# A change to a kernel

A Trainium2 kernel in Tile for eight cores. Each change is traced through the code before it is run; then its result is given, and at the end why.

## The inputs

From the reference program:

~~~python
D_MODEL = 2048
BATCH = 1
SEQ = 512
DEPTH = 1
CHUNK = 64
CONV_WIDTH = D_MODEL
CONV_K = 3
SSM_WIDTH = D_MODEL // 2
SSM_GROUP = 16
SSM_GROUPS = SSM_WIDTH // SSM_GROUP
SSM_STATE = 64
DT_MIN = 0.001
DT_MAX = 0.1
RMS_EPS = 1e-6
_SIZES = (CONV_WIDTH, CONV_WIDTH, CONV_WIDTH, CONV_WIDTH,
          SSM_WIDTH, SSM_WIDTH,
          D_MODEL, D_MODEL)
N_IN = int(sum(_SIZES))
SPLITS = tuple(int(s) for s in np.cumsum(_SIZES)[:-1])
kernel_name = "hybrid_conv_s5_gated_encoder"
_drawn_inputs = setup_float32
def setup_float32(seed: int = 0) -> dict:
    key = jax.random.key(0)
    ks = jax.random.split(key, 20)
    f32 = jnp.float32
    n = lambda k, shape, s: jax.random.normal(k, shape, f32) * s
    res_scale = 1.0 / math.sqrt(2.0 * DEPTH)
    G, P, c = SSM_GROUPS, SSM_STATE, SSM_GROUP
    a_im_base = math.pi * jnp.arange(P, dtype=f32)
    return {
        "x": n(ks[0], (BATCH, SEQ, D_MODEL), 1.0),
        "norm_g": 1.0 + n(ks[1], (DEPTH, D_MODEL), 0.02),
        "w_in": n(ks[2], (DEPTH, D_MODEL, N_IN), D_MODEL ** -0.5),
        "conv_w": n(ks[3], (DEPTH, CONV_K, CONV_WIDTH), CONV_K ** -0.5),
        "w_out_a": n(ks[4], (DEPTH, CONV_WIDTH, D_MODEL), CONV_WIDTH ** -0.5),
        "a_re": -0.5 + n(ks[5], (DEPTH, G, P), 0.01),
        "a_im": a_im_base + n(ks[6], (DEPTH, G, P), 0.01),
        "log_dt": jax.random.uniform(ks[7], (DEPTH, G), f32,
                                     math.log(DT_MIN), math.log(DT_MAX)),
        "b_re": n(ks[8], (DEPTH, G, P, c), (2.0 * c) ** -0.5),
        "b_im": n(ks[9], (DEPTH, G, P, c), (2.0 * c) ** -0.5),
        "c_re": n(ks[10], (DEPTH, G, c, P), (2.0 * P) ** -0.5),
        "c_im": n(ks[11], (DEPTH, G, c, P), (2.0 * P) ** -0.5),
        "d_skip": n(ks[12], (DEPTH, G, c), 1.0),
        "w_glu": n(ks[13], (DEPTH, SSM_WIDTH, SSM_WIDTH), SSM_WIDTH ** -0.5),
        "b_glu": n(ks[14], (DEPTH, SSM_WIDTH), 0.02),
        "w_out_b": n(ks[15], (DEPTH, SSM_WIDTH, D_MODEL), SSM_WIDTH ** -0.5),
        "w_o": n(ks[16], (DEPTH, D_MODEL, D_MODEL), D_MODEL ** -0.5 * res_scale),
        "final_g": 1.0 + n(ks[17], (D_MODEL,), 0.02),
    }
def setup_float32(seed=0):
    import zlib
    import numpy as np
    out = dict(_drawn_inputs(seed))
    spreads = {}
    factors = {'norm_g': 5.742,
     'a_re': 64.0,
     'a_im': 64.0,
     'log_dt': 64.0,
     'b_re': 64.0,
     'b_im': 64.0,
     'c_re': 64.0,
     'c_im': 64.0,
     'b_glu': 200.0,
     'final_g': 22.465,
     'd_skip': 4.719,
     'w_glu': 6.535,
     'w_out_b': 4.125}
    for name, (base, spread) in spreads.items():
        noise = np.random.default_rng([zlib.crc32(name.encode()), seed]).standard_normal(out[name].shape)
        drawn = base * np.exp(spread * noise) if base else spread * noise
        out[name] = __import__('jax').numpy.asarray(drawn.astype(out[name].dtype))
    for name, factor in factors.items():
        out[name] = (out[name] * factor).astype(out[name].dtype)
    return out
def setup_inputs():
    return {k: jnp.asarray(v).astype(jnp.bfloat16) for k, v in setup_float32(0).items()}
~~~

## The kernel

This version passes the check below.

~~~python
import math
import concourse.bass as bass
from concourse import mybir
from concourse.masks import make_identity
from concourse.replica_groups import CoreAddress, get_dma_mask_from_physical, logical_to_physical_core_id
BF = mybir.dt.bfloat16
F32 = mybir.dt.float32
ALU = mybir.AluOpType
ACT = mybir.ActivationFunctionType
PSUM = bass.MemoryType.PSUM
ALL = ("core_a", "core_b", "hbm")
GROUPS = [list(range(8))]
MAGIC = 12582912.0
TWO_PI = 6.2831849
EPS = 1e-6
def input_shard_spec():
    return {
        "conv_w": (None, None, ALL),
        "w_out_a": (None, None, ALL),
        "a_re": (None, ALL, None),
        "a_im": (None, ALL, None),
        "log_dt": (None, ALL),
        "b_re": (None, ALL, None, None),
        "b_im": (None, ALL, None, None),
        "c_re": (None, ALL, None, None),
        "c_im": (None, ALL, None, None),
        "d_skip": (None, ALL, None),
        "w_glu": (None, None, ALL),
        "b_glu": (None, ALL),
        "w_out_b": (None, None, ALL),
    }
def kernel(tc, ins, outs):
    nc = tc.nc
    V, S, P, T = nc.vector, nc.scalar, nc.gpsimd, nc.tensor
    with (
        tc.tile_pool(name="sb", bufs=1) as sb,
        tc.tile_pool(name="wk", bufs=2) as wk,
        tc.tile_pool(name="w8", bufs=7) as w8,
        tc.tile_pool(name="mm", bufs=5, space=PSUM) as mm,
        tc.tile_pool(name="aux", bufs=3, space=PSUM) as aux,
    ):
        ybAll = sb.tile([128, 8, 512], BF, name="ybAll")
        yb2All = sb.tile([128, 8, 512], BF, name="yb2All")
        yaAll = sb.tile([128, 2, 8, 512], BF, name="yaAll")
        MA = [sb.tile([128, 8, 64], BF, name=f"MA{h}") for h in range(2)]
        G = [ybAll, yb2All]
        shared = [ybAll[:], yb2All[:], yaAll[:], MA[0][:], MA[1][:]]
        E = mybir.EngineType
        with (
            tc.collective(replica_groups=GROUPS, shared_outs=shared, sems=8) as cc,
            tc.manual_schedule(engines={E.PE, E.Activation, E.DVE, E.Pool, E.SP}),
        ):
            x = ins["x"][0]
            xv = x.rearrange("(j t) d -> j t d", t=4)
            w_in = ins["w_in"][0].rearrange("(k p) n -> p k n", p=128)
            rows = sb.tile([36, 128], BF, name="rows")
            ldt = sb.tile([36, 2], BF, name="ldt")
            xin2 = [w8.tile([128, 4, 1024], BF, name="wseg") for _ in range(2)]
            xT = sb.tile([128, 16, 512], BF, name="xT")
            wv = w8.tile([128, 16, 256], BF, name="wseg")
            wcg = w8.tile([128, 16, 256], BF, name="wseg")
            wuz = w8.tile([128, 16, 256], BF, name="wseg")
            wu, wz = wuz[:].rearrange("p (a k) n -> p a (k n)", a=2)[:, 0].rearrange("p (k n) -> p k n", n=128), \
                wuz[:].rearrange("p (a k) n -> p a (k n)", a=2)[:, 1].rearrange("p (k n) -> p k n", n=128)
            V.memset(rows[:], 0.0)
            S.dma_start(out=rows[0:16, :], in_=ins["norm_g"][0].rearrange("(k p) -> k p", p=128))
            def load_x(c):
                nc.sync.dma_start(out=xin2[c // 4][:, :, (c % 4) * 256:(c % 4 + 1) * 256], in_=xv[:, :, c * 256:(c + 1) * 256])
            load_x(0)
            load_x(1)
            pid = nc.sync.partition_id()
            def load_a(c):
                ks = slice(c * 4, (c + 1) * 4)
                nc.sync.dma_start(out=wu[:, ks, :], in_=w_in[:, ks, bass.ds(pid * 128 + 8192, 128)])
                nc.sync.dma_start(out=wv[:, ks, :], in_=w_in[:, ks, bass.ds(pid * 256, 256)])
                nc.sync.dma_start(out=wcg[:, ks, :], in_=w_in[:, ks, bass.ds(pid * 256 + 4096, 256)])
            for c in range(4):
                load_a(c)
                if c < 3:
                    load_x(2 * c + 2)
                    load_x(2 * c + 3)
            wrm = wk.tile([128, 512], BF, name="wrm", bufs=1)
            V.memset(wrm[:], 0.0)
            pw_ = mm.tile([128, 512], F32, name="mt")
            for _ in range(8):
                T.matmul(pw_[:], lhsT=wrm[:, 0:128], rhs=wrm[:], start=True, stop=True)
            idf = sb.tile([128, 128], F32, name="idf")
            make_identity(nc, idf[:])
            idb = sb.tile([128, 128], BF, name="idb")
            V.tensor_copy(out=idb[:], in_=idf[:])
            P.dma_start(out=ldt[32:36, :], in_=ins["log_dt"][0].rearrange("(a b) -> a b", b=2))
            P.dma_start(out=rows[16:20, :], in_=ins["a_re"][0].rearrange("(a b) p -> a (b p)", b=2))
            P.dma_start(out=rows[20:24, :], in_=ins["a_im"][0].rearrange("(a b) p -> a (b p)", b=2))
            P.dma_start(out=rows[24:30, :], in_=ins["conv_w"][0].rearrange("k (i p) -> (k i) p", p=128))
            P.dma_start(out=rows[30:31, :], in_=ins["b_glu"][:, :])
            P.dma_start(out=rows[31:32, :], in_=ins["d_skip"].rearrange("o g c -> o (g c)"))
            Bn = sb.tile([128, 2, 4, 16], BF, name="Bn")
            Cn = sb.tile([128, 2, 2, 64], BF, name="Cn")
            for r, nm in enumerate(("re", "im")):
                P.dma_start(out=Cn[:, r, 0, :], in_=ins["c_" + nm][0].rearrange("g c p -> (g c) p"))
            for r, nm in enumerate(("re", "im")):
                P.dma_start(out=Bn[:, r], in_=ins["b_" + nm][0].rearrange("(a b) p c -> (b p) a c", b=2))
            jot = sb.tile([128, 128], F32, name="jot")
            P.iota(jot[:], pattern=[[1, 128]], base=0, channel_multiplier=0,
                   allow_small_or_imprecise_dtypes=True)
            Btz = sb.tile([128, 2, 4, 4, 2, 16], BF, name="Btz")
            P.memset(Btz[:], 0.0)
            CLb = sb.tile([128, 2, 4, 5, 2, 16], BF, name="CLb")
            P.memset(CLb[:], 0.0)
            D = sb.tile([128, 4, 4, 32], BF, name="D")
            P.memset(D[:], 0.0)
            SR = sb.tile([128, 4, 129], BF, name="SR")
            SI = sb.tile([128, 4, 129], BF, name="SI")
            P.memset(SR[:, :, 0:1], 0.0)
            P.memset(SI[:, :, 0:1], 0.0)
            def load_seg(off):
                t = w8.tile([128, 16, 256], BF, name="wseg")
                nc.sync.dma_start(out=t[:], in_=w_in[:, :, bass.ds(pid * 256 + off, 256)])
                return t
            wbg = load_seg(2048)
            nc.sync.dma_start(out=wz[:], in_=w_in[:, :, bass.ds(pid * 128 + 9216, 128)])
            wza = load_seg(6144)
            wglu = sb.tile([128, 8, 128], BF, name="wglu")
            nc.sync.dma_start(out=wglu[:], in_=ins["w_glu"][0].rearrange("(s p) e -> p s e", p=128))
            png = aux.tile([128, 128], BF, name="ax")
            T.transpose(png[:, 0:16], rows[0:16, :], idb[0:16, 0:16])
            ng = sb.tile([128, 16], F32, name="ng")
            V.tensor_copy(out=ng[:], in_=png[:, 0:16])
            onesf = sb.tile([128, 128], F32, name="onesf")
            V.memset(onesf[:], 1.0)
            mh = sb.tile([128, 4], F32, name="mh")
            V.memset(mh[:], -0.5)
            hpi = sb.tile([128, 1], F32, name="hpi")
            V.memset(hpi[:], TWO_PI / 4)
            sel = sb.tile([128, 128], F32, name="sel")
            for a in range(4):
                pr = slice(a * 32, (a + 1) * 32)
                V.tensor_copy(out=sel[pr, :].rearrange("p (b c) -> p b c", b=4),
                              in_=idf[pr, pr].unsqueeze(1).to_broadcast([32, 4, 32]))
            gm = sb.tile([128, 4], F32, name="gm")
            V.memset(gm[:], 0.0)
            for a in range(4):
                V.memset(gm[a * 32:(a + 1) * 32, a:a + 1], 1.0)
            def t4(name):
                return sb.tile([128, 4], F32, name=name)
            prm = sb.tile([128, 36], F32, name="prm")
            are, aim, ldc = prm[:, 16:20], prm[:, 20:24], prm[:, 32:36]
            cwc = lambda tap, i: prm[:, 24 + 2 * tap + i:25 + 2 * tap + i]
            dt, xr, th, nn, f1, f4 = (t4(n) for n in ("dt", "xr", "th", "nn", "f1", "f4"))
            den, fre, fim, tmp4, pr_ = (t4(n) for n in ("den", "fre", "fim", "tmp4", "pr_"))
            xt = sb.tile([128, 4, 5], F32, name="xt")
            ph5 = sb.tile([128, 4, 5], F32, name="ph5")
            sn5 = sb.tile([128, 4, 5], F32, name="sn5")
            cs5 = sb.tile([128, 4, 5], F32, name="cs5")
            sinj = sb.tile([128, 4, 128], F32, name="sinj")
            cosj = sb.tile([128, 4, 128], F32, name="cosj")
            D0 = sb.tile([128, 4, 128], F32, name="D0")
            bgl = sb.tile([128, 1], F32, name="bgl")
            Bb = sb.tile([128, 2, 4, 16], F32, name="Bb")
            BT = sb.tile([128, 2, 4, 128], BF, name="BT")
            Cz = sb.tile([128, 2, 4, 16], F32, name="Cz")
            dg32 = sb.tile([128, 4, 32], F32, name="dg32")
            rbU = sb.tile([128, 128], F32, name="rbU")
            fl = lambda t: t[:].rearrange("p a b -> p (a b)")
            def s_params():
                V.tensor_copy(out=rows[32:36, :].rearrange("a (b p) -> a b p", b=2),
                              in_=ldt[32:36, :].unsqueeze(2).to_broadcast([4, 2, 64]))
                ppr = aux.tile([128, 128], BF, name="ax")
                T.transpose(ppr[:, 0:36], rows[:], idb[0:36, 0:36])
                V.tensor_copy(out=prm[:, 16:36], in_=ppr[:, 16:36])
                V.tensor_scalar(out=bgl[:], in0=prm[:, 30:31], scalar1=0.5, scalar2=None, op0=ALU.mult)
                V.tensor_scalar(out=gm[:], in0=gm[:], scalar1=prm[:, 31:32], scalar2=None, op0=ALU.mult)
            def s_dskip():
                pd = aux.tile([128, 4], F32, name="ax")
                T.matmul(pd[:], lhsT=sel[:], rhs=gm[:], start=True, stop=True)
                V.tensor_tensor(out=dg32[:], in0=sel[:, 0:32].unsqueeze(1).to_broadcast([128, 4, 32]),
                                in1=pd[:].unsqueeze(2).to_broadcast([128, 4, 32]), op=ALU.mult)
                V.tensor_tensor(out=den[:], in0=are, in1=are, op=ALU.mult)
                V.tensor_tensor(out=tmp4[:], in0=aim, in1=aim, op=ALU.mult)
                V.tensor_tensor(out=den[:], in0=den[:], in1=tmp4[:], op=ALU.add)
                V.reciprocal(out=den[:], in_=den[:])
            def turns(ph, n_):
                V.tensor_scalar(out=n_, in0=ph, scalar1=MAGIC, scalar2=None, op0=ALU.add)
                V.tensor_scalar(out=n_, in0=n_, scalar1=MAGIC, scalar2=None, op0=ALU.subtract)
                V.tensor_tensor(out=ph, in0=ph, in1=n_, op=ALU.subtract)
                V.scalar_tensor_tensor(out=n_, in0=ph, scalar=-1.0, in1=ph, op0=ALU.mult, op1=ALU.max)
            def s_exp():
                S.activation(dt[:], ldc, ACT.Exp)
            def s_phase():
                V.tensor_tensor(out=xr[:], in0=are, in1=dt[:], op=ALU.mult)
                V.tensor_tensor(out=xt[:], in0=xr[:].unsqueeze(2).to_broadcast([128, 4, 5]),
                                in1=jot[:, 0:5].unsqueeze(1).to_broadcast([128, 4, 5]), op=ALU.mult)
                V.tensor_tensor(out=th[:], in0=aim, in1=dt[:], op=ALU.mult)
                C1 = 6.28125
                C2 = 2.0 * math.pi - C1
                V.tensor_scalar(out=nn[:], in0=th[:], scalar1=1.0 / (2.0 * math.pi), scalar2=MAGIC, op0=ALU.mult, op1=ALU.add)
                V.tensor_scalar(out=nn[:], in0=nn[:], scalar1=MAGIC, scalar2=None, op0=ALU.subtract)
                V.scalar_tensor_tensor(out=f1[:], in0=nn[:], scalar=-C1, in1=th[:], op0=ALU.mult, op1=ALU.add)
                V.scalar_tensor_tensor(out=f1[:], in0=nn[:], scalar=-C2, in1=f1[:], op0=ALU.mult, op1=ALU.add)
                V.tensor_scalar(out=f1[:], in0=f1[:], scalar1=1.0 / (2.0 * math.pi), scalar2=None, op0=ALU.mult)
            a5 = sb.tile([128, 4, 5], F32, name="a5")
            def s_pow():
                S.activation(xt[:], xt[:], ACT.Exp)
                V.tensor_tensor(out=ph5[:], in0=f1[:].unsqueeze(2).to_broadcast([128, 4, 5]),
                                in1=jot[:, 0:5].unsqueeze(1).to_broadcast([128, 4, 5]), op=ALU.mult)
                turns(ph5[:], a5[:])
                V.tensor_scalar(out=nn[:], in0=f1[:], scalar1=4.0, scalar2=MAGIC, op0=ALU.mult, op1=ALU.add)
                V.tensor_scalar(out=nn[:], in0=nn[:], scalar1=MAGIC, scalar2=None, op0=ALU.subtract)
                V.scalar_tensor_tensor(out=f4[:], in0=f1[:], scalar=4.0, in1=nn[:], op0=ALU.mult, op1=ALU.subtract)
            def s_sin5():
                S.activation(sn5[:], ph5[:], ACT.Sin, scale=TWO_PI)
                S.activation(cs5[:], a5[:], ACT.Sin, scale=-TWO_PI, bias=hpi[:])
            phj = wk.tile([128, 4, 128], F32, name="f", bufs=5)
            aj = wk.tile([128, 4, 128], F32, name="f", bufs=5)
            def s_tab1():
                P.tensor_copy(out=D0[:], in_=xt[:, :, 4:5].to_broadcast([128, 4, 128]))
                P.memset(D0[:, :, 0:1], 0.0)
                V.tensor_tensor(out=phj[:], in0=f4[:].unsqueeze(2).to_broadcast([128, 4, 128]),
                                in1=jot[:].unsqueeze(1).to_broadcast([128, 4, 128]), op=ALU.mult)
                V.tensor_scalar(out=aj[:], in0=phj[:], scalar1=MAGIC, scalar2=None, op0=ALU.add)
            def s_tab2():
                V.tensor_scalar(out=aj[:], in0=aj[:], scalar1=MAGIC, scalar2=None, op0=ALU.subtract)
                V.tensor_tensor(out=phj[:], in0=phj[:], in1=aj[:], op=ALU.subtract)
                V.scalar_tensor_tensor(out=aj[:], in0=phj[:], scalar=-1.0, in1=phj[:], op0=ALU.mult, op1=ALU.max)
            def s_sinj():
                S.activation(sinj[:], phj[:], ACT.Sin, scale=TWO_PI)
                S.activation(cosj[:], aj[:], ACT.Sin, scale=-TWO_PI, bias=hpi[:])
                dmy = wk.tile([128, 1], F32, name="dmy")
                S.activation(dmy[:], hpi[:], ACT.Gelu_apprx_tanh)
            def s_ratio():
                V.tensor_tensor(out=cs5[:], in0=cs5[:], in1=xt[:], op=ALU.mult)
                V.tensor_tensor(out=sn5[:], in0=sn5[:], in1=xt[:], op=ALU.mult)
                pi_ = sn5[:, :, 1]
                V.tensor_scalar(out=pr_[:], in0=cs5[:, :, 1], scalar1=1.0, scalar2=None, op0=ALU.subtract)
                V.tensor_tensor(out=fre[:], in0=pr_[:], in1=are, op=ALU.mult)
                V.tensor_tensor(out=tmp4[:], in0=pi_, in1=aim, op=ALU.mult)
                V.tensor_tensor(out=fre[:], in0=fre[:], in1=tmp4[:], op=ALU.add)
                V.tensor_tensor(out=fre[:], in0=fre[:], in1=den[:], op=ALU.mult)
                V.tensor_tensor(out=fim[:], in0=pi_, in1=are, op=ALU.mult)
                V.tensor_tensor(out=tmp4[:], in0=pr_[:], in1=aim, op=ALU.mult)
                V.tensor_tensor(out=fim[:], in0=fim[:], in1=tmp4[:], op=ALU.subtract)
                V.tensor_tensor(out=fim[:], in0=fim[:], in1=den[:], op=ALU.mult)
            def cmul(eng, tag, shape, ar, ai, br, bi, outs_, conj=False):
                n = 1
                for d in shape[1:]:
                    n *= d
                dims = "abc"[:len(shape) - 1]
                pat = f"p ({' '.join(dims)}) -> p {' '.join(dims)}"
                kw = {d: s for d, s in zip(dims[:-1], shape[1:-1])}
                tv = []
                for q in range(2):
                    t_ = wk.tile([128, n], F32, name=f"cm{tag}{q}", bufs=1)
                    tv.append(t_[:].rearrange(pat, **kw))
                eng.tensor_tensor(out=tv[0], in0=ar, in1=br, op=ALU.mult)
                eng.tensor_tensor(out=tv[1], in0=ai, in1=bi, op=ALU.mult)
                for ps, o_re, _ in outs_:
                    eng.tensor_tensor(out=o_re, in0=tv[0][ps], in1=tv[1][ps], op=ALU.add if conj else ALU.subtract)
                eng.tensor_tensor(out=tv[0], in0=ar, in1=bi, op=ALU.mult)
                eng.tensor_tensor(out=tv[1], in0=ai, in1=br, op=ALU.mult)
                for ps, _, o_im in outs_:
                    eng.tensor_tensor(out=o_im, in0=tv[0][ps], in1=tv[1][ps], op=ALU.subtract if conj else ALU.add)
            HALF = [slice(0, 64), slice(64, 128)]
            def s_bb():
                bc16 = lambda ap: ap.unsqueeze(2).to_broadcast([128, 4, 16])
                cmul(V, "a", [128, 4, 16], bc16(fre[:]), bc16(fim[:]), Bn[:, 0], Bn[:, 1],
                     [(slice(0, 128), Bb[:, 0], Bb[:, 1])])
            def s_b():
                pw = lambda t: t[:, :, 0:4][:, :, ::-1].unsqueeze(3).to_broadcast([128, 4, 4, 16])
                bb = lambda r: Bb[:, r].unsqueeze(2).to_broadcast([128, 4, 4, 16])
                cmul(V, "b", [128, 4, 4, 16], pw(cs5), pw(sn5), bb(0), bb(1),
                     [(HALF[b], Btz[HALF[b], 0, :, :, b, :], Btz[HALF[b], 1, :, :, b, :]) for b in range(2)])
            def s_bt(r):
                pbt = aux.tile([128, 512], BF, name="ax")
                for gp in range(4):
                    T.transpose(pbt[:, gp * 128:(gp + 1) * 128],
                                Btz[:, r, gp].rearrange("p a b c -> p (a b c)"), idb[:])
                if r == 0:
                    V.tensor_copy(out=BT[:, r].rearrange("p a b -> p (a b)"), in_=pbt[:])
                else:
                    S.copy(out=BT[:, r].rearrange("p a b -> p (a b)"), in_=pbt[:])
            def s_ct():
                V.tensor_copy(out=Cn[:, :, 1, :], in_=Cn[:, :, 0, :])
                for r in range(2):
                    pct = aux.tile([128, 128], BF, name="ax")
                    T.transpose(pct[:], Cn[:, r].rearrange("p d c -> p (d c)"), idb[:])
                    pcv = pct[:].rearrange("p (a b c) -> p a b c", a=4, b=2)
                    for b in range(2):
                        V.tensor_scalar(out=Cz[HALF[b], r], in0=pcv[HALF[b], :, b, :],
                                        scalar1=-1.0 if r else 1.0, scalar2=None, op0=ALU.mult)
            def s_c():
                pw = lambda t: t[:].unsqueeze(3).to_broadcast([128, 4, 5, 16])
                cc_ = lambda r: Cz[:, r].unsqueeze(2).to_broadcast([128, 4, 5, 16])
                cmul(P, "c", [128, 4, 5, 16], pw(cs5), pw(sn5), cc_(0), cc_(1),
                     [(HALF[b], CLb[HALF[b], 0, :, :, b, :], CLb[HALF[b], 1, :, :, b, :]) for b in range(2)], conj=True)
            def s_taps():
                pk = aux.tile([128, 4, 4, 32], F32, name="ax")
                for gp in range(4):
                    for r in range(2):
                        for s_ in range(4):
                            T.matmul(pk[s_ * 32:(s_ + 1) * 32, gp].rearrange("p t c -> p (t c)"),
                                     lhsT=Btz[:, r, gp, 3].rearrange("p b c -> p (b c)"),
                                     rhs=CLb[:, r, gp, 0:4].rearrange("p t b c -> p (t b c)"),
                                     start=r == 0, stop=r == 1, tile_position=(0, s_ * 32))
                V.tensor_tensor(out=pk[:, :, 0, :], in0=pk[:, :, 0, :], in1=dg32[:], op=ALU.add)
                for s_ in range(4):
                    pr = slice(s_ * 32, (s_ + 1) * 32)
                    if s_ < 2:
                        S.copy(out=D[pr, :, s_:4, :], in_=pk[pr, :, 0:4 - s_, :])
                    else:
                        V.tensor_copy(out=D[pr, :, s_:4, :], in_=pk[pr, :, 0:4 - s_, :])
            ssq = sb.tile([128, 2, 4], F32, name="ssq")
            rst = sb.tile([128, 4], F32, name="rst")
            rb = sb.tile([128, 512], F32, name="rb")
            rb2 = sb.tile([128, 512], F32, name="rb2")
            rbh = sb.tile([128, 512], BF, name="rbh")
            def s_ssq(hf, i, eng):
                jk = wk.tile([128, 2, 512], F32, name="jk")
                jv = jk[:].rearrange("p a b -> p (a b)")
                if eng == "v":
                    V.scalar_tensor_tensor(out=jv, in0=xin2[hf][:, i, :], scalar=1.0, in1=xin2[hf][:, i, :],
                                           op0=ALU.mult, op1=ALU.mult, accum_out=ssq[:, hf, i:i + 1])
                else:
                    S.activation(jv, xin2[hf][:, i, :], ACT.Square, accum_out=ssq[:, hf, i:i + 1])
            def s_rstd():
                V.tensor_tensor(out=rst[:], in0=ssq[:, 0], in1=ssq[:, 1], op=ALU.add)
                V.tensor_scalar(out=rst[:], in0=rst[:], scalar1=1.0 / 2048.0, scalar2=EPS, op0=ALU.mult, op1=ALU.add)
                P.tensor_tensor(out=rst[:], in0=rst[:], in1=mh[:], op=ALU.pow)
            def s_rb():
                prb = aux.tile([128, 512], F32, name="ax")
                for i in range(4):
                    dg = wk.tile([128, 128], F32, name="dg")
                    V.tensor_scalar(out=dg[:], in0=idf[:], scalar1=rst[:, i:i + 1], scalar2=None, op0=ALU.mult)
                    T.matmul(prb[:, i * 128:(i + 1) * 128], lhsT=onesf[:], rhs=dg[:], start=True, stop=True)
                for t in range(4):
                    V.tensor_copy(out=rbU[t * 32:(t + 1) * 32, :], in_=prb[t * 32:(t + 1) * 32, t * 128:(t + 1) * 128])
                V.tensor_copy(out=rb[:], in_=prb[:])
                S.activation(rb2[:], prb[:], ACT.Square)
                S.activation(rbh[:], prb[:], ACT.Copy, scale=0.25)
            steps = {
                2: [s_params],
                3: [s_exp, s_dskip],
                4: [s_phase, lambda: s_ssq(0, 0, "s")],
                5: [s_pow, s_ct, lambda: s_ssq(0, 1, "s")],
                6: [s_sin5, s_tab1],
                7: [s_tab2, lambda: s_ssq(0, 2, "s")],
                8: [s_ratio, s_sinj],
                9: [s_bb, s_c, lambda: s_ssq(0, 3, "s")],
                10: [s_b, lambda: s_ssq(1, 0, "s")],
                11: [lambda: s_ssq(1, 1, "s")],
                12: [lambda: s_bt(0), lambda: s_ssq(1, 3, "v"), lambda: s_ssq(1, 2, "s"), s_rstd],
                13: [lambda: s_bt(1)],
                14: [s_rb],
            }
            pu = mm.tile([128, 512], F32, name="mt")
            pv = [mm.tile([128, 512], F32, name="mt") for _ in range(2)]
            pcg = [mm.tile([128, 512], F32, name="mt") for _ in range(2)]
            def xtr(k):
                pt = aux.tile([128, 512], BF, name="ax")
                for i in range(4):
                    T.transpose(pt[:, i * 128:(i + 1) * 128], xin2[k // 8][:, i, (k % 8) * 128:(k % 8 + 1) * 128], idb[:])
                if k % 2 == 0:
                    V.tensor_scalar(out=xT[:, k, :], in0=pt[:], scalar1=ng[:, k:k + 1], scalar2=None, op0=ALU.mult)
                else:
                    S.activation(xT[:, k, :], pt[:], ACT.Copy, scale=ng[:, k:k + 1])
            def u_tiles(ks):
                for k in ks:
                    for gp in range(4):
                        for t in range(4):
                            T.matmul(pu[t * 32:(t + 1) * 32, gp * 128:(gp + 1) * 128], lhsT=wu[:, k, gp * 32:(gp + 1) * 32],
                                     rhs=xT[:, k, t * 128:(t + 1) * 128], start=k == 0 and gp == 0, stop=k == 15 and gp == 3,
                                     tile_position=(0, t * 32), skip_group_check=True)
            xtr(0)
            for k in range(16):
                if k == 15:
                    u_tiles(range(12, 16))
                if k < 15:
                    xtr(k + 1)
                st, sp = k == 0, k == 15
                for i in range(2):
                    T.matmul(pv[i][:], lhsT=wv[:, k, i * 128:(i + 1) * 128], rhs=xT[:, k, :], start=st, stop=sp)
                for i in range(2):
                    T.matmul(pcg[i][:], lhsT=wcg[:, k, i * 128:(i + 1) * 128], rhs=xT[:, k, :], start=st, stop=sp)
                if k in (3, 7, 11):
                    u_tiles(range(k - 3, k + 1))
                for f in steps.get(k, ()):
                    f()
            wga = load_seg(10240)
            wgb = load_seg(12288)
            wob = sb.tile([128, 8, 256], BF, name="wob")
            nc.sync.dma_start(out=wob[:], in_=ins["w_out_b"][0].rearrange("(s p) e -> p s e", p=128))
            woa = sb.tile([128, 16, 256], BF, name="woa")
            nc.sync.dma_start(out=woa[:], in_=ins["w_out_a"][0].rearrange("(s p) e -> p s e", p=128))
            xo = sb.tile([128, 2, 512], BF, name="xo")
            xown = x[bass.ds(pid * 64, 64), :].rearrange("(h q) d -> q h d", h=2)
            for ec in range(4):
                nc.sync.dma_start(out=xo[ec * 32:(ec + 1) * 32], in_=xown[:, :, ec * 512:(ec + 1) * 512])
            fg = sb.tile([128, 512], BF, name="fg")
            for ec in range(4):
                nc.sync.dma_start(out=fg[ec * 32:(ec + 1) * 32, :],
                                  in_=ins["final_g"][ec * 512:(ec + 1) * 512].partition_broadcast(32))
            wo = []
            wov = ins["w_o"][0].rearrange("(k p) e -> p k e", p=128)
            def load_wo(q):
                if q < 7:
                    t = w8.tile([128, 2, 2048], BF, name="wseg")[:]
                else:
                    t = xT[:, 0:8, :].rearrange("p (a k) n -> p a (k n)", a=2)
                nc.sync.dma_start(out=t, in_=wov[:, 2 * q:2 * q + 2, :])
                wo.append(t)
            def proj(w, i, wide=True, mid=None):
                ps = mm.tile([128, 512], F32, name="mt")
                for k in range(16):
                    if mid is not None and k == 4:
                        mid()
                    T.matmul(ps[:], lhsT=w[:, k, i * 128:(i + 1) * 128] if wide else w[:, k, :],
                             rhs=xT[:, k, :], start=k == 0, stop=k == 15)
                return ps
            U = sb.tile([128, 4, 128], BF, name="U")
            V.tensor_tensor(out=U[:], in0=pu[:].rearrange("p (a b) -> p a b", a=4),
                            in1=rbU[:].unsqueeze(1).to_broadcast([128, 4, 128]), op=ALU.mult)
            t1 = [wk.tile([128, 512], F32, name="f", bufs=5) for _ in range(2)]
            cvp = [wk.tile([128, 6, 128], BF, name="cvp") for i in range(2)]
            def t1_(i):
                V.tensor_tensor(out=t1[i][:], in0=pv[i][:], in1=rb2[:], op=ALU.mult)
            def cvp_(i):
                V.tensor_tensor(out=cvp[i][:, 2:6, :].rearrange("p a b -> p (a b)"), in0=pcg[i][:], in1=t1[i][:], op=ALU.mult)
            t1_(0)
            pE = [aux.tile([128, 512], F32, name="ax") for _ in range(2)]
            def e_in():
                for r in range(2):
                    for gp in range(4):
                        T.matmul(pE[r][:, gp * 128:(gp + 1) * 128], lhsT=BT[:, r, gp, :], rhs=U[:, gp, :], start=True, stop=True)
            pbg = [proj(wbg, 0, mid=e_in)]
            pbg.append(proj(wbg, 1))
            ca, sa, d0 = fl(cosj), fl(sinj), fl(D0)
            g12 = wk.tile([128, 2, 512], F32, name="jk")
            g1, g2 = g12[:, 0, :], g12[:, 1, :]
            g3_ = wk.tile([128, 512], F32, name="f", bufs=5)
            g3 = g3_[:]
            h12 = wk.tile([128, 2, 512], F32, name="jk")
            h1, h2 = h12[:, 0, :], h12[:, 1, :]
            V.tensor_tensor(out=g1, in0=pE[0][:], in1=ca, op=ALU.mult)
            V.tensor_tensor(out=g3, in0=pE[1][:], in1=sa, op=ALU.mult)
            V.tensor_tensor(out=g1, in0=g1, in1=g3, op=ALU.add)
            V.tensor_tensor_scan(h1, d0, g1, 0.0, op0=ALU.mult, op1=ALU.add)
            V.tensor_tensor(out=g2, in0=pE[1][:], in1=ca, op=ALU.mult)
            V.tensor_tensor(out=g3, in0=pE[0][:], in1=sa, op=ALU.mult)
            V.tensor_tensor(out=g2, in0=g2, in1=g3, op=ALU.subtract)
            V.tensor_tensor_scan(h2, d0, g2, 0.0, op0=ALU.mult, op1=ALU.add)
            t1_(1)
            v3 = lambda t: t.rearrange("p (a b) -> p a b", a=4)
            V.tensor_tensor(out=g1, in0=h1, in1=ca, op=ALU.mult)
            V.tensor_tensor(out=g2, in0=h2, in1=sa, op=ALU.mult)
            V.tensor_tensor(out=SR[:, :, 1:129], in0=v3(g1), in1=v3(g2), op=ALU.subtract)
            V.tensor_tensor(out=g1, in0=h2, in1=ca, op=ALU.mult)
            V.tensor_tensor(out=g2, in0=h1, in1=sa, op=ALU.mult)
            V.tensor_tensor(out=SI[:, :, 1:129], in0=v3(g1), in1=v3(g2), op=ALU.add)
            cvp_(0)
            cvp_(1)
            s_taps()
            pza = [proj(wza, 0)]
            pz = proj(wz, 0, wide=False)
            pY = aux.tile([128, 512], F32, name="ax")
            gr = [slice(gp * 32, (gp + 1) * 32) for gp in range(4)]
            for t in range(4):
                for gp in range(4):
                    T.matmul(pY[gr[gp], t * 128:(t + 1) * 128], lhsT=D[:, gp, t, :], rhs=U[:, gp, :],
                             start=t == 0, stop=False, tile_position=(0, gp * 32), skip_group_check=True)
            for r, st_ in enumerate((SR, SI)):
                for t in range(4):
                    for gp in range(4):
                        T.matmul(pY[gr[gp], t * 128:(t + 1) * 128],
                                 lhsT=CLb[:, r, gp, t + 1].rearrange("p b c -> p (b c)"),
                                 rhs=st_[:, gp, 0:128], start=False, stop=r == 1 and t == 3,
                                 tile_position=(0, gp * 32), skip_group_check=True)
            yb = sb.tile([128, 512], BF, name="yb")
            S.activation(yb[:], pY[:], ACT.Gelu_apprx_tanh)
            cc.remote_dma_broadcast_einops(ybAll[:], yb[:], remote_sem=cc.sems[0], repeat="R p f -> S p R f")
            cc.wait_inc(cc.sems[0], 16, acquire=[ybAll[:]])
            for q in range(4):
                load_wo(q)
            def tanh_half(out, in_, bias=None):
                if bias is None:
                    S.activation(out, in_, ACT.Tanh, scale=0.5)
                else:
                    S.activation(out, in_, ACT.Tanh, scale=0.5, bias=bias)
            cb = [wk.tile([128, 512], F32, name="f", bufs=5) for _ in range(2)]
            for i in range(2):
                V.memset(cvp[i][:, 0:2, 0:1], 0.0)
                V.tensor_copy(out=cvp[i][:, 0:2, 1:128], in_=cvp[i][:, 4:6, 0:127])
                tap = lambda b: cvp[i][:, b:b + 4, :].rearrange("p a b -> p (a b)")
                co = wk.tile([128, 512], BF, name="co")
                V.tensor_scalar(out=co[:], in0=tap(0), scalar1=cwc(0, i), scalar2=None, op0=ALU.mult)
                V.scalar_tensor_tensor(out=co[:], in0=tap(1), scalar=cwc(1, i), in1=co[:], op0=ALU.mult, op1=ALU.add)
                V.scalar_tensor_tensor(out=co[:], in0=tap(2), scalar=cwc(2, i), in1=co[:], op0=ALU.mult, op1=ALU.add)
                V.tensor_tensor(out=cb[i][:], in0=pbg[i][:], in1=co[:], op=ALU.mult)
                P.tensor_tensor(out=cb[i][:], in0=cb[i][:], in1=rbh[:], op=ALU.mult)
            zs = wk.tile([128, 512], F32, name="f", bufs=5)
            V.tensor_tensor(out=zs[:], in0=pz[:], in1=rb[:], op=ALU.mult)
            zt = sb.tile([128, 512], BF, name="zt")
            tanh_half(zt[:], zs[:])
            zq = sb.tile([128, 512], BF, name="zq")
            V.tensor_scalar(out=zs[:], in0=zs[:], scalar1=0.125, scalar2=None, op0=ALU.mult)
            V.scalar_tensor_tensor(out=zq[:], in0=zt[:], scalar=1.0, in1=zs[:], op0=ALU.add, op1=ALU.mult)
            perm_in = lambda ap: ap.rearrange("p (ts h j) -> p h ts j", h=2, j=8)
            perm_out = lambda ap: ap.rearrange("p (h ts j) -> p h ts j", h=2, j=8)
            def ya_tile(i):
                za = wk.tile([128, 512], F32, name="f", bufs=5)
                V.tensor_tensor(out=za[:], in0=pza[i][:], in1=rb[:], op=ALU.mult)
                zt_ = wk.tile([128, 512], BF, name="zt_")
                tanh_half(zt_[:], za[:])
                V.tensor_tensor(out=za[:], in0=za[:], in1=cb[i][:], op=ALU.mult)
                ya = wk.tile([128, 512], BF, name="ya")
                for h in range(2):
                    V.scalar_tensor_tensor(out=perm_out(ya[:])[:, h], in0=perm_in(zt_[:])[:, h], scalar=1.0,
                                           in1=perm_in(za[:])[:, h], op0=ALU.add, op1=ALU.mult)
                cc.remote_dma_broadcast_einops(yaAll[:, i], ya[:], remote_sem=cc.sems[2 + i], repeat="R p f -> S p R f")
                cc.wait_inc(cc.sems[2 + i], 16, acquire=[yaAll[:, i]])
            sg = {}
            def gate(w, i, nm):
                ps = proj(w, i)
                gs = wk.tile([128, 512], F32, name="f", bufs=5)
                V.tensor_tensor(out=gs[:], in0=ps[:], in1=rb[:], op=ALU.mult)
                t_ = sb.tile([128, 512], BF, name=f"s{nm}{i}")
                tanh_half(t_[:], gs[:])
                sg[nm, i] = t_
            pza.append(proj(wza, 1))
            ya_tile(0)
            pgl = mm.tile([128, 512], F32, name="mt")
            for s in range(8):
                T.matmul(pgl[:], lhsT=wglu[:, s, :], rhs=ybAll[:, s, :], start=s == 0, stop=s == 7)
            gt = sb.tile([128, 512], BF, name="gt")
            tanh_half(gt[:], pgl[:], bias=bgl[:])
            gq = sb.tile([128, 512], BF, name="gq")
            V.tensor_tensor(out=gq[:], in0=yb[:], in1=zq[:], op=ALU.mult)
            yb2 = sb.tile([128, 512], BF, name="yb2")
            for h in range(2):
                V.scalar_tensor_tensor(out=perm_out(yb2[:])[:, h], in0=perm_in(gt[:])[:, h], scalar=1.0,
                                       in1=perm_in(gq[:])[:, h], op0=ALU.add, op1=ALU.mult)
            cc.remote_dma_broadcast_einops(yb2All[:], yb2[:], remote_sem=cc.sems[1], repeat="R p f -> S p R f")
            cc.wait_inc(cc.sems[1], 16, acquire=[yb2All[:]])
            ya_tile(1)
            gate(wga, 0, "ga")
            gate(wga, 1, "ga")
            for q in range(4, 6):
                load_wo(q)
            gate(wgb, 0, "gb")
            gate(wgb, 1, "gb")
            for q in range(6, 8):
                load_wo(q)
            for h in range(2):
                hs = slice(h * 256, (h + 1) * 256)
                m = wk.tile([128, 8, 2, 8, 4], BF, name="m")
                for i in range(2):
                    es = slice(i * 128, (i + 1) * 128)
                    pyb = mm.tile([128, 512], F32, name="mt")
                    for s in range(8):
                        T.matmul(pyb[:, 0:256], lhsT=wob[:, s, es], rhs=yb2All[:, s, hs], start=s == 0, stop=s == 7)
                    pya = mm.tile([128, 512], F32, name="mt")
                    for ii in range(2):
                        for s in range(8):
                            T.matmul(pya[:, 0:256], lhsT=woa[:, s * 2 + ii, es], rhs=yaAll[:, ii, s, hs],
                                     start=ii == 0 and s == 0, stop=ii == 1 and s == 7)
                    v_ = lambda ap: ap.rearrange("p (ts j) -> p ts j", j=8)
                    mb = wk.tile([128, 256], F32, name="mb")
                    ma = wk.tile([128, 256], F32, name="ma")
                    V.scalar_tensor_tensor(out=v_(mb[:]), in0=perm_in(sg["gb", i][:])[:, h], scalar=1.0,
                                           in1=v_(pyb[:, 0:256]), op0=ALU.add, op1=ALU.mult)
                    V.scalar_tensor_tensor(out=v_(ma[:]), in0=perm_in(sg["ga", i][:])[:, h], scalar=1.0,
                                           in1=v_(pya[:, 0:256]), op0=ALU.add, op1=ALU.mult)
                    q4 = lambda ap: ap.rearrange("p (t s j) -> p t s j", t=4, s=8)
                    V.tensor_tensor(out=m[:, :, i].rearrange("p s j t -> p t s j"), in0=q4(ma[:]), in1=q4(mb[:]), op=ALU.add)
                cc.remote_dma_broadcast_einops(MA[h][:], m[:].rearrange("p s i j t -> p s (i j t)"),
                                               remote_sem=cc.sems[4 + h], rearrange="R p S f -> S p R f")
                cc.wait_inc(cc.sems[4 + h], 16, acquire=[MA[h][:]])
            ov = outs[0][0].rearrange("(r h q) (ec e) -> h ec q r e", r=8, h=2, ec=4)
            for h in range(2):
                po = mm.tile([128, 512], F32, name="mt")
                for ec in range(4):
                    T.matmul(po[ec * 32:(ec + 1) * 32, :], lhsT=idb[ec * 32:(ec + 1) * 32, ec * 32:(ec + 1) * 32],
                             rhs=xo[ec * 32:(ec + 1) * 32, h, :],
                             start=True, stop=False)
                for k in range(16):
                    for ec in range(4):
                        T.matmul(po[ec * 32:(ec + 1) * 32, :], lhsT=MA[h][:, k // 2, (k % 2) * 32:(k % 2) * 32 + 32],
                                 rhs=wo[k // 2][:, k % 2, ec * 512:(ec + 1) * 512], start=False, stop=k == 15)
                sq = wk.tile([128, 1], F32, name="sq")
                jk3 = wk.tile([128, 512], BF, name="jk3")
                S.activation(jk3[:], po[:], ACT.Square, accum_out=sq[:])
                rg = wk.tile([128, 512], F32, name="f", bufs=5)
                V.tensor_tensor(out=rg[:], in0=po[:], in1=fg[:], op=ALU.mult)
                pq = aux.tile([128, 1], F32, name="ax")
                T.matmul(pq[:], lhsT=sel[:], rhs=sq[:], start=True, stop=True)
                rs = wk.tile([128, 1], F32, name="rs")
                V.tensor_scalar(out=rs[:], in0=pq[:], scalar1=1.0 / 2048.0, scalar2=EPS, op0=ALU.mult, op1=ALU.add)
                P.tensor_tensor(out=rs[:], in0=rs[:], in1=mh[:, 0:1], op=ALU.pow)
                fo = G[h][:, 0, :]
                V.tensor_scalar(out=fo, in0=rg[:], scalar1=rs[:], scalar2=None, op0=ALU.mult)
                for arm in tc.SwitchCoreId([E.Pool]):
                    rank = arm.logical % 8
                    at = lambda r: logical_to_physical_core_id(arm.logical - rank + r, arm.node_id_4)
                    masks = [get_dma_mask_from_physical(at(r), at(0)) for r in range(8)]
                    if rank:
                        to = CoreAddress.from_physical(at(0))
                        cc.remote_dma(G[h][:, rank, :], fo, remote_sem=cc.sems[6 + h], pid=to.pnc, routing_id=to.rid,
                                      dma_engine_mask=masks[rank])
                    else:
                        cc.wait_inc(cc.sems[6 + h], sum(bin(m).count("1") for m in masks[1:]), acquire=[G[h][:]])
                for ec in range(4):
                    nc.sync.dma_start(out=ov[h, ec], in_=G[h][ec * 32:(ec + 1) * 32])
~~~

## The check

Each version is built for the chip and then run in the instruction-level simulator with its race detector on. The run must end, and the outputs must be finite and agree with the reference within bounds. A version can fail by a data race, a semaphore race, a deadlock, NaN or inf, wrong values, a read of memory that it has not written, or a refusal by the build. The simulator fills memory that was never written with NaN and refuses most reads of bytes that still belong to an earlier tile. Tile gives a tile its slot at its first write; tiles of one tag take their slots in the order in which the code first writes them, while other ready work may be reordered; a deadlock over slots is found when the kernel is built. The race detector takes semaphore waits and drains, with what follows from them, as order. Queue order serves between TensorE's matmuls and transposes, except in the row-tile case below; on another engine it does not order a compute instruction's write after an earlier compute instruction's read, whatever the distance. It also counts as data races, when nothing orders them, two engines on one PSUM bank and 32-partition quadrant, reads included; two matmuls from different row tiles of one tiling mode into one bank and quadrant; and two Pool instructions in which different Q7 cores both read or both write the same 16 partitions, the cores being counted from each operand's start partition. A wait on an engine's compute instruction covers its earlier compute instructions. Most reads of SBUF or PSUM bytes last written under another tensor's name are refused, padding included.

## Change 1, to the kernel above

~~~diff
--- before.py
+++ after.py
@@ -130,6 +130,8 @@
             V.memset(onesf[:], 1.0)
             mh = sb.tile([128, 4], F32, name="mh")
             V.memset(mh[:], -0.5)
+            epsc = sb.tile([128, 1], F32, name="epsc")
+            V.memset(epsc[:], EPS)
             hpi = sb.tile([128, 1], F32, name="hpi")
             V.memset(hpi[:], TWO_PI / 4)
             sel = sb.tile([128, 128], F32, name="sel")
@@ -210,8 +212,8 @@
             def s_sin5():
                 S.activation(sn5[:], ph5[:], ACT.Sin, scale=TWO_PI)
                 S.activation(cs5[:], a5[:], ACT.Sin, scale=-TWO_PI, bias=hpi[:])
-            phj = wk.tile([128, 4, 128], F32, name="f", bufs=5)
-            aj = wk.tile([128, 4, 128], F32, name="f", bufs=5)
+            phj = wk.tile([128, 4, 128], F32, name="f", bufs=7)
+            aj = wk.tile([128, 4, 128], F32, name="f", bufs=7)
             def s_tab1():
                 P.tensor_copy(out=D0[:], in_=xt[:, :, 4:5].to_broadcast([128, 4, 128]))
                 P.memset(D0[:, :, 0:1], 0.0)
@@ -316,8 +318,8 @@
             def s_ssq(hf, i, eng):
                 jk = wk.tile([128, 2, 512], F32, name="jk")
                 jv = jk[:].rearrange("p a b -> p (a b)")
-                if eng == "v":
-                    V.scalar_tensor_tensor(out=jv, in0=xin2[hf][:, i, :], scalar=1.0, in1=xin2[hf][:, i, :],
+                if eng != "s":
+                    (V if eng == "v" else P).scalar_tensor_tensor(out=jv, in0=xin2[hf][:, i, :], scalar=1.0, in1=xin2[hf][:, i, :],
                                            op0=ALU.mult, op1=ALU.mult, accum_out=ssq[:, hf, i:i + 1])
                 else:
                     S.activation(jv, xin2[hf][:, i, :], ACT.Square, accum_out=ssq[:, hf, i:i + 1])
@@ -338,18 +340,17 @@
                 S.activation(rbh[:], prb[:], ACT.Copy, scale=0.25)
             steps = {
                 2: [s_params],
-                3: [s_exp, s_dskip],
+                3: [s_exp, s_dskip, lambda: s_ssq(0, 3, "p")],
                 4: [s_phase, lambda: s_ssq(0, 0, "s")],
-                5: [s_pow, s_ct, lambda: s_ssq(0, 1, "s")],
-                6: [s_sin5, s_tab1],
-                7: [s_tab2, lambda: s_ssq(0, 2, "s")],
-                8: [s_ratio, s_sinj],
-                9: [s_bb, s_c, lambda: s_ssq(0, 3, "s")],
+                5: [s_pow],
+                6: [s_sin5, s_tab1, lambda: s_ssq(0, 1, "s")],
+                7: [s_tab2],
+                8: [s_ratio, s_sinj, s_ct],
+                9: [s_bb, lambda: s_ssq(1, 3, "p"), lambda: s_ssq(0, 2, "s")],
                 10: [s_b, lambda: s_ssq(1, 0, "s")],
-                11: [lambda: s_ssq(1, 1, "s")],
-                12: [lambda: s_bt(0), lambda: s_ssq(1, 3, "v"), lambda: s_ssq(1, 2, "s"), s_rstd],
-                13: [lambda: s_bt(1)],
-                14: [s_rb],
+                11: [lambda: s_ssq(1, 2, "v"), lambda: s_ssq(1, 1, "s"), s_rstd, s_c],
+                12: [lambda: s_bt(0)],
+                13: [s_rb, lambda: s_bt(1)],
             }
             pu = mm.tile([128, 512], F32, name="mt")
             pv = [mm.tile([128, 512], F32, name="mt") for _ in range(2)]
@@ -358,7 +359,7 @@
                 pt = aux.tile([128, 512], BF, name="ax")
                 for i in range(4):
                     T.transpose(pt[:, i * 128:(i + 1) * 128], xin2[k // 8][:, i, (k % 8) * 128:(k % 8 + 1) * 128], idb[:])
-                if k % 2 == 0:
+                if k % 3 != 2:
                     V.tensor_scalar(out=xT[:, k, :], in0=pt[:], scalar1=ng[:, k:k + 1], scalar2=None, op0=ALU.mult)
                 else:
                     S.activation(xT[:, k, :], pt[:], ACT.Copy, scale=ng[:, k:k + 1])
@@ -418,10 +419,16 @@
             U = sb.tile([128, 4, 128], BF, name="U")
             V.tensor_tensor(out=U[:], in0=pu[:].rearrange("p (a b) -> p a b", a=4),
                             in1=rbU[:].unsqueeze(1).to_broadcast([128, 4, 128]), op=ALU.mult)
-            t1 = [wk.tile([128, 512], F32, name="f", bufs=5) for _ in range(2)]
+            t1 = [wk.tile([128, 512], F32, name="f", bufs=7) for _ in range(2)]
             cvp = [wk.tile([128, 6, 128], BF, name="cvp") for i in range(2)]
+            def evac(ps, mul, out=None):
+                f = wk.tile([128, 512], F32, name="f", bufs=7) if out is None else out
+                S.copy(out=f[:], in_=ps[:])
+                if mul is not None:
+                    P.tensor_tensor(out=f[:], in0=f[:], in1=mul[:], op=ALU.mult)
+                return f
             def t1_(i):
-                V.tensor_tensor(out=t1[i][:], in0=pv[i][:], in1=rb2[:], op=ALU.mult)
+                evac(pv[i], rb2, t1[i])
             def cvp_(i):
                 V.tensor_tensor(out=cvp[i][:, 2:6, :].rearrange("p a b -> p (a b)"), in0=pcg[i][:], in1=t1[i][:], op=ALU.mult)
             t1_(0)
@@ -430,12 +437,13 @@
                 for r in range(2):
                     for gp in range(4):
                         T.matmul(pE[r][:, gp * 128:(gp + 1) * 128], lhsT=BT[:, r, gp, :], rhs=U[:, gp, :], start=True, stop=True)
-            pbg = [proj(wbg, 0, mid=e_in)]
-            pbg.append(proj(wbg, 1))
+            t1_(1)
+            pbg = [evac(proj(wbg, 0, mid=e_in), rbh)]
+            pbg.append(evac(proj(wbg, 1), rbh))
             ca, sa, d0 = fl(cosj), fl(sinj), fl(D0)
             g12 = wk.tile([128, 2, 512], F32, name="jk")
             g1, g2 = g12[:, 0, :], g12[:, 1, :]
-            g3_ = wk.tile([128, 512], F32, name="f", bufs=5)
+            g3_ = wk.tile([128, 512], F32, name="f", bufs=7)
             g3 = g3_[:]
             h12 = wk.tile([128, 2, 512], F32, name="jk")
             h1, h2 = h12[:, 0, :], h12[:, 1, :]
@@ -447,7 +455,6 @@
             V.tensor_tensor(out=g3, in0=pE[0][:], in1=sa, op=ALU.mult)
             V.tensor_tensor(out=g2, in0=g2, in1=g3, op=ALU.subtract)
             V.tensor_tensor_scan(h2, d0, g2, 0.0, op0=ALU.mult, op1=ALU.add)
-            t1_(1)
             v3 = lambda t: t.rearrange("p (a b) -> p a b", a=4)
             V.tensor_tensor(out=g1, in0=h1, in1=ca, op=ALU.mult)
             V.tensor_tensor(out=g2, in0=h2, in1=sa, op=ALU.mult)
@@ -458,8 +465,8 @@
             cvp_(0)
             cvp_(1)
             s_taps()
-            pza = [proj(wza, 0)]
-            pz = proj(wz, 0, wide=False)
+            pza = [evac(proj(wza, 0), rb)]
+            zs = evac(proj(wz, 0, wide=False), rb)
             pY = aux.tile([128, 512], F32, name="ax")
             gr = [slice(gp * 32, (gp + 1) * 32) for gp in range(4)]
             for t in range(4):
@@ -484,7 +491,7 @@
                     S.activation(out, in_, ACT.Tanh, scale=0.5)
                 else:
                     S.activation(out, in_, ACT.Tanh, scale=0.5, bias=bias)
-            cb = [wk.tile([128, 512], F32, name="f", bufs=5) for _ in range(2)]
+            cb = pbg
             for i in range(2):
                 V.memset(cvp[i][:, 0:2, 0:1], 0.0)
                 V.tensor_copy(out=cvp[i][:, 0:2, 1:128], in_=cvp[i][:, 4:6, 0:127])
@@ -494,9 +501,6 @@
                 V.scalar_tensor_tensor(out=co[:], in0=tap(1), scalar=cwc(1, i), in1=co[:], op0=ALU.mult, op1=ALU.add)
                 V.scalar_tensor_tensor(out=co[:], in0=tap(2), scalar=cwc(2, i), in1=co[:], op0=ALU.mult, op1=ALU.add)
                 V.tensor_tensor(out=cb[i][:], in0=pbg[i][:], in1=co[:], op=ALU.mult)
-                P.tensor_tensor(out=cb[i][:], in0=cb[i][:], in1=rbh[:], op=ALU.mult)
-            zs = wk.tile([128, 512], F32, name="f", bufs=5)
-            V.tensor_tensor(out=zs[:], in0=pz[:], in1=rb[:], op=ALU.mult)
             zt = sb.tile([128, 512], BF, name="zt")
             tanh_half(zt[:], zs[:])
             zq = sb.tile([128, 512], BF, name="zq")
@@ -505,8 +509,7 @@
             perm_in = lambda ap: ap.rearrange("p (ts h j) -> p h ts j", h=2, j=8)
             perm_out = lambda ap: ap.rearrange("p (h ts j) -> p h ts j", h=2, j=8)
             def ya_tile(i):
-                za = wk.tile([128, 512], F32, name="f", bufs=5)
-                V.tensor_tensor(out=za[:], in0=pza[i][:], in1=rb[:], op=ALU.mult)
+                za = pza[i]
                 zt_ = wk.tile([128, 512], BF, name="zt_")
                 tanh_half(zt_[:], za[:])
                 V.tensor_tensor(out=za[:], in0=za[:], in1=cb[i][:], op=ALU.mult)
@@ -519,12 +522,12 @@
             sg = {}
             def gate(w, i, nm):
                 ps = proj(w, i)
-                gs = wk.tile([128, 512], F32, name="f", bufs=5)
+                gs = wk.tile([128, 512], F32, name="f", bufs=7)
                 V.tensor_tensor(out=gs[:], in0=ps[:], in1=rb[:], op=ALU.mult)
                 t_ = sb.tile([128, 512], BF, name=f"s{nm}{i}")
                 tanh_half(t_[:], gs[:])
                 sg[nm, i] = t_
-            pza.append(proj(wza, 1))
+            pza.append(evac(proj(wza, 1), rb))
             ya_tile(0)
             pgl = mm.tile([128, 512], F32, name="mt")
             for s in range(8):
@@ -546,6 +549,8 @@
                 load_wo(q)
             gate(wgb, 0, "gb")
             gate(wgb, 1, "gb")
+            dmy2 = wk.tile([128, 1], F32, name="dmy")
+            S.activation(dmy2[:], epsc[:], ACT.Sqrt)
             for q in range(6, 8):
                 load_wo(q)
             for h in range(2):
@@ -587,15 +592,14 @@
                 sq = wk.tile([128, 1], F32, name="sq")
                 jk3 = wk.tile([128, 512], BF, name="jk3")
                 S.activation(jk3[:], po[:], ACT.Square, accum_out=sq[:])
-                rg = wk.tile([128, 512], F32, name="f", bufs=5)
+                rg = wk.tile([128, 512], F32, name="f", bufs=7)
                 V.tensor_tensor(out=rg[:], in0=po[:], in1=fg[:], op=ALU.mult)
                 pq = aux.tile([128, 1], F32, name="ax")
                 T.matmul(pq[:], lhsT=sel[:], rhs=sq[:], start=True, stop=True)
                 rs = wk.tile([128, 1], F32, name="rs")
-                V.tensor_scalar(out=rs[:], in0=pq[:], scalar1=1.0 / 2048.0, scalar2=EPS, op0=ALU.mult, op1=ALU.add)
-                P.tensor_tensor(out=rs[:], in0=rs[:], in1=mh[:, 0:1], op=ALU.pow)
+                S.activation(rs[:], pq[:], ACT.Sqrt, scale=1.0 / 2048.0, bias=epsc[:])
                 fo = G[h][:, 0, :]
-                V.tensor_scalar(out=fo, in0=rg[:], scalar1=rs[:], scalar2=None, op0=ALU.mult)
+                V.tensor_scalar(out=fo, in0=rg[:], scalar1=rs[:], scalar2=None, op0=ALU.divide)
                 for arm in tc.SwitchCoreId([E.Pool]):
                     rank = arm.logical % 8
                     at = lambda r: logical_to_physical_core_id(arm.logical - rank + r, arm.node_id_4)
~~~

### Trace

**Step 1. Hunks in order.**
- `epsc`: new [128,1] F32 tile in `sb`, memset to EPS.
- Tag "f": bufs 5 becomes 7.
- `s_ssq`: a third choice, Pool, for `scalar_tensor_tensor` with `accum_out`; tag "jk", tile `ssq`.
- - `steps`: s_ct, s_c, s_ssq, s_rstd and s_rb move.
- `xtr`: evacuation splits by `k % 3`.
- `evac`: ScalarE copies PSUM to "f", Pool multiplies in place; used for `t1`, `pbg`, `pza`, `zs`.
- `t1_(1)` moves ahead of the `wbg` projections.
- `cb = pbg`; the Pool multiply by `rbh` after the convolution goes, as do the VectorE multiplies for `zs` and `za`.
- `dmy2`: Sqrt on `epsc`, tag "dmy".
- Tail: `rs` is a ScalarE Sqrt of `pq`; `fo` divides by `rs`; the Pool pow goes.

**Step 2. Space.** Two more "f" slots add 4096 bytes and `epsc` 32, so the sum is formed, per partition, in 32-byte units.
- `sb`: collective buffers 34816; with rows, ldt, xT 51488; through jot 53536; through SI 61280; through gm, `epsc` included, 64544; through rbU 75808; through rbh 80992; the wob-to-gates group 26624, giving 107616.
- `w8`: 7 × 8192 = 57344, giving 164960.
- `wk`: wrm 1024, f 14336, cm tiles 5120, jk 8192, dg 1024, dmy 64, cvp 3072, co, zt_ and ya 6144, m 2048, ma and mb 4096, sq 64, jk3 2048, rs 64: 47296.

The total is 212256. The Trainium skill gives 224 KiB less 16 KiB of descriptor scratch, about 208 KiB. About 600 bytes remain. It fits unless the builder reserves more, which the printed lines do not show.

**Step 3. Is the Pool square-sum legal?** Operands are `xin2[hf][:, i, :]` (BF, SBUF), `jv` (F32, SBUF) and one `ssq` column (SBUF). None is PSUM, so the rule that GpSimd cannot touch PSUM is met. The accumulator output is F32 and each call has its own column. The Trainium skill describes accumulator outputs for VectorE and ScalarE and does not say whether Pool's `scalar_tensor_tensor` has one. This stays open as a build risk.

**Step 4. Are all eight `ssq` columns written before `s_rstd`?** (0,3) at k=3, (0,0) at 4, (0,1) at 6, (1,3) and (0,2) at 9, (1,0) at 10, (1,2) and (1,1) at 11. In list 11 `s_rstd` follows the last two. All eight are present, once each. `s_rb` at 13 reads `rst` after that.

**Step 5. "jk", two slots.** First writes: P, S, S, P, S, S, V, S, then g12, h12. The third tile can take the slot of the Pool instruction at k=3, which waits only for the `xin2[0]` loads and earlier Pool work (identity, DMAs, memsets). The fourth, on Pool at k=9, waits for ScalarE at k=4 or 6. Each `s_ssq` tile has one writer and no reader, so every wait points backward and no cycle forms.

**Step 6. Moved parameter steps.** `s_ct` at 8 reads `Cn` and writes `Cz`; `s_c` at 11 reads `Cz` and the `cs5`/`sn5` that `s_ratio` scaled at 8. No later line alters `cs5`. `CLb` is first read in `s_taps`, after the loop. `s_b` at 10 still precedes both `s_bt` calls, and `BT` is first read in `e_in`. On Pool, `s_c` now sits between the pow on `rst` and the first `evac` multiply. Those touch `rst`, `mh`, `t1[0]` and `rb2`, none of which `s_c` names, so its half-partition writes meet no new shared bytes.

**Step 7. "f", seven slots.** Order: phj, aj, t1[0], t1[1], pbg0, pbg1, g3, pza0, zs, pza1, four gates, two rg. g3 takes the seventh slot. pza0 and zs can take phj's and aj's, free after `s_sinj`. pza1 can take t1[0]'s, free after `cvp_(0)`. Gate 1 can use t1[1]'s, gate 2 pbg0's (read last in `ya_tile(0)`), gate 3 pbg1's (`ya_tile(1)`), gate 4 g3's. rg0 and rg1 can use pza0's and zs's. Every release precedes its claimant in the code.

**Step 8. PSUM and queue cycles.** "mm" first writes: pw_, pv0, pv1, pcg0, pcg1, then pu at k=3 in pw_'s slot. pbg0 and pbg1 can take pv0's and pv1's, released by the ScalarE copies in `t1_(0)` and `t1_(1)`, both written before the projections. pza0 can use pcg0's after `cvp_(0)`, whose input t1[0] needs only ScalarE and Pool. ScalarE order is t1, t1, pbg0, pbg1, the copies of `s_taps`, pza0, zs, Gelu. The `s_taps` copies need VectorE's add, which follows `cvp_(1)`; that depends on pE from `e_in`, earlier on TensorE. "aux": pE0, pE1, pk, then pY in a pE slot, freed by VectorE before `s_taps`. Can ScalarE block VectorE while VectorE blocks ScalarE? No such pair appears.

**Step 9. `evac` data.** `S.copy` reads PSUM and writes F32 SBUF; Pool then reads SBUF only. `rb`, `rb2` and `rbh` come from `s_rb` at 13, ahead of every use. In `ya_tile`, tanh reads `za` before VectorE overwrites it in place; the tile's tracked write-after-read covers that. `cb[i] = pbg[i]*co` is also elementwise in place.

**Step 10. Values.** Before: `pbg*co*rbh`; now `(pbg*rbh)*co`. `za` and `zs` are still the projection times `rb`; `t1` is still `pv*rb2`. These differ only in rounding.

**Step 11. Pool waits.** The removed multiplies by `rbh` sat after `cc.wait_inc(cc.sems[0]...)`; now the pza1 multiply sits there. Each core issues its yb broadcast before that wait, and yb needs neither pza1 nor its multiply. If the wait holds Pool, it still ends. The engine that holds it is not printed.

**Step 12. Tail.** `pq` is PSUM read by ScalarE, and `epsc` is written by VectorE long before. `rs = sqrt(pq/2048 + eps)`; dividing by it equals the earlier multiply by the power −0.5. The Trainium skill gives sqrt a loose budget but measures 58 ULP, far below BF output rounding. `dmy` has two tiles in two slots. Did the pow order the remote send? The send reads `fo`, written by VectorE, so that dependency remains. Remote writes into `G[h]` are still preceded by the MA exchange, which follows the reads of `ybAll` and `yb2All`.

**Step 13. Weighing.** No race, cycle, unwritten read or value change was found. First in order of meeting would be a build refusal of the Pool `accum_out`, then the narrow space margin; neither follows from a printed line. The riskiest new access is Pool's write of `ssq[:, hf, i:i + 1]`, closed for ordering by `s_rstd` standing last among its users in list 11. A pass is forecast.

Verdict before the run: it passes the check (chance of passing: 64 in 100).

### Result

The version was refused by the build.

~~~text
ValueError: I-386: Engine Pool is invalid for TensorScalarPtr instruction. Must be DVE. A scalar_tensor_tensor runs only on the Vector engine (DVE), and the compiler refuses the program. Use nc.vector.scalar_tensor_tensor
~~~

## Trying a fix

Step 3 found this call but doubted only its accumulator; I-386 refuses the whole instruction on Pool. In `s_ssq`, `"p"` at lists 3 and 9 selects `P`. No other printed Pool call is a `scalar_tensor_tensor`. Both sums need an engine that has it: VectorE, the message's DVE.

~~~diff
--- before.py
+++ after.py
@@ -320,5 +320,5 @@
                 jv = jk[:].rearrange("p a b -> p (a b)")
                 if eng != "s":
-                    (V if eng == "v" else P).scalar_tensor_tensor(out=jv, in0=xin2[hf][:, i, :], scalar=1.0, in1=xin2[hf][:, i, :],
+                    V.scalar_tensor_tensor(out=jv, in0=xin2[hf][:, i, :], scalar=1.0, in1=xin2[hf][:, i, :],
                                            op0=ALU.mult, op1=ALU.mult, accum_out=ssq[:, hf, i:i + 1])
                 else:
~~~

All three non-ScalarE square sums now use the VectorE form that passed before the change. The order of the "jk" tiles is the same, each wait points backward, and the early sums wait only for `xin2` loads and older work. All eight `ssq` columns still precede `s_rstd`. No tile is added. What remains is the rest of the change, which the refusal hid: the narrow space margin, the divide by `rs` and the new ScalarE tail. A pass is more likely. Chance of passing: 76 in 100.

The patched version stopped with an error in the simulator.

~~~text
concourse.bass_interp.WorkerFailure: Worker process crashed during simulation: 1 (exit code 1), 2 (exit code 1), 3 (exit code 1), 4 (exit code 1), 5 (exit code 1), 6 (exit code 1), 7 (exit code 1), 8 (exit code 1)
Worker 1 raised NotImplementedError: DVE TensorScalarPtr wait:S[Activation_88]>=41 out=[dt.bfloat16@ybAll_109_set:[[4096, 128], [1, 512]]] in=[dt.float32@f_1424_set:[[512, 128], [1, 512]], dt.float32@rs_1428_set:[[1, 128], [1, 1]]] op0=AluOpType.divide reverse0=False op1=AluOpType.bypass reverse1=False apply_transpose=False is_tensor_scalar_addr=False is_scalar_tensor_tensor=False is_tensor_tensor_scan=False negate_second_output=False  update:S[DVE_88]++1 layer=timed_kernel: divide has no VectorE implementation on trn2 (neuron-cc rejects it); use GpSimd
(The other workers' errors are in this exception's `raised`, and on stderr.)
~~~

### A second try, on top of the first

The first fault is gone: the build accepts the square sums. A second one, which that refusal hid, now shows. Worker 1 names a DVE instruction with `op0=AluOpType.divide`, inputs `f_1424` and `rs_1428`, and output `ybAll_109`. That is `fo = G[h][:, 0, :]` at h = 0, written by `V.tensor_scalar` from `rg` and `rs`. The change made `rs` a square root in place of the power -0.5, and so turned the multiply into a divide, which VectorE does not implement on trn2. The same line serves h = 1, and no other printed line divides. The repair has to supply 1 / `rs` and multiply. `V.reciprocal` on the [128, 1] tile does so, as for `den`; this keeps the Sqrt and leaves Pool, which the message suggests, out of the tail's arithmetic.

~~~diff
--- before.py
+++ after.py
@@ -600,5 +600,6 @@
                 S.activation(rs[:], pq[:], ACT.Sqrt, scale=1.0 / 2048.0, bias=epsc[:])
                 fo = G[h][:, 0, :]
-                V.tensor_scalar(out=fo, in0=rg[:], scalar1=rs[:], scalar2=None, op0=ALU.divide)
+                V.reciprocal(out=rs[:], in_=rs[:])
+                V.tensor_scalar(out=fo, in0=rg[:], scalar1=rs[:], scalar2=None, op0=ALU.mult)
                 for arm in tc.SwitchCoreId([E.Pool]):
                     rank = arm.logical % 8
~~~

The kernel already uses both a VectorE reciprocal and a multiply by a per-partition scalar. The Sqrt keeps its bias above zero, so the reciprocal is finite, and Tile orders ScalarE's write, the reciprocal and the multiply through `rs`. No tile or byte is added. The run reached the tail's `fo` at h = 0, so most of the rest has executed; races reported at the end and the final values are the open risk. Chance of passing: 86 in 100.

The patched version passed the check.

The run confirms both edits together: the square sums on VectorE, and `V.reciprocal` with `ALU.mult` in the tail. The second edit was not run without the first, and the patched version was not run on a chip. The patch cures both faults. It moves Pool's two square sums to VectorE, and it replaces the direct divide by a reciprocal and a multiply, one more VectorE instruction per tail half. The code shows no further place to mend.

## Why change 1 failed

Two rules decide, and both come from the messages. A `scalar_tensor_tensor` exists on VectorE alone, so the build refuses one issued on Pool. An `op0=ALU.divide` has no VectorE implementation on trn2, which the simulator reports once the build is past. Before the change both rules were kept: the square sums ran on ScalarE and VectorE, and the tail multiplied by a power that Pool had formed.

On a chip. The build refuses this version, so no program exists and nothing reaches a chip.

The trace in hindsight. Step 3 reached the site but asked the wrong question. It checked operand memory and dtype, then narrowed the doubt to whether Pool's form "has one", meaning an accumulator output. It took for granted that Pool has the instruction at all. Step 13 then ranked a build refusal of the Pool `accum_out` first, not one of the engine, and still forecast a pass.

The printed code gave a warning, though not a proof. Before the change every `scalar_tensor_tensor` was issued by `V`, while Pool's elementwise work was `tensor_tensor`, `tensor_copy` and `memset`, so the Pool form had no precedent in the kernel.

Step 11 is wrong to speak of an engine that holds the wait: by default `cc.wait_inc` executes nothing and holds no engine.

Step 12 checked the algebra of `op0=ALU.divide` but not its legality on VectorE, and the first try's run stopped there. The divide had no precedent in the kernel either, while `V.reciprocal` had one in `s_dskip`. The patched version uses that with `ALU.mult`. The byte total in step 2 recounts to 212256, though its subtotal of 75808 "through rbU" already includes `a5`, which is declared after `rbU`; without it the subtotal is 75712.

To carry over. When a change moves an instruction to another engine or gives it another operation, check first that this engine has that instruction and that operation at all, before checking operands, ordering and algebra; a `scalar_tensor_tensor` is refused on Pool, and a divide on VectorE has no implementation on trn2. A form that the passing kernel never issues on that engine is a reason to lower the chance when its legality cannot be established.
